# A change to a kernel

A Trainium2 kernel in Tile. Each change is traced through the code before it is run; then its result is given, and at the end why.

## The inputs

From the reference program:

~~~python
D_MODEL = 1024
BATCH = 1
SEQ = 128
DEPTH = 2
DEC_BATCH = 1
DEC_SEQ = 512
PAST_LEN = 128
GRID_W = 64
CHUNK = 64
H_A = 4
DK_A = 128
DV_A = 128
D_A = H_A * DV_A
H_B = 4
DK_B = 128
DV_B = 128
D_B = H_B * DV_B
D_MIX = D_A + D_B
D_FF = 2816
ROPE_BASE = 10000.0
EPS = 1e-6
GATE_FLOOR = 1e-12
IN_SIZES = [H_A * DK_A, H_A * DK_A, H_A * DK_A, D_A, D_A, H_B * DK_B, H_B * DK_B, D_B, D_B]
IN_OFFSETS = [int(v) for v in np.cumsum(IN_SIZES)[:-1]]
D_IN = int(sum(IN_SIZES))
kernel_name = "hybrid_hgrn2_retention_diffusion_step"
_drawn_inputs = setup_inputs
def setup_inputs(seed: int = 0) -> dict:
    key = jax.random.key(seed)
    ks = jax.random.split(key, 20)
    nrm = lambda k, shape, s: jax.random.normal(k, shape, jnp.float32) * s
    base_logit = jnp.log(2.0 ** (5.0 + jnp.arange(H_B, dtype=jnp.float32)) - 1.0)
    return {
        "x_prompt": nrm(ks[0], (BATCH, SEQ, D_MODEL), 1.0),
        "x_sample": nrm(ks[1], (DEC_BATCH, DEC_SEQ, D_MODEL), 1.0),
        "state_hgrn": nrm(ks[2], (DEC_BATCH, DEPTH, 2, H_A, DK_A, DV_A), 0.5),
        "state_ret": nrm(ks[3], (DEC_BATCH, DEPTH, 2, H_B, DK_B, DV_B), 0.5),
        "c": nrm(ks[4], (DEC_BATCH, D_MODEL), 1.0),
        "c_ctx": nrm(ks[5], (D_MODEL,), 1.0),
        "ada_w": nrm(ks[6], (DEPTH, D_MODEL, 6 * D_MODEL), 0.5 * D_MODEL ** -0.5),
        "ada_b": nrm(ks[7], (DEPTH, 6 * D_MODEL), 0.02),
        "norm_mix": 1.0 + nrm(ks[8], (DEPTH, D_MODEL), 0.05),
        "norm_ffn": 1.0 + nrm(ks[9], (DEPTH, D_MODEL), 0.05),
        "w_in": nrm(ks[10], (DEPTH, D_MODEL, D_IN), D_MODEL ** -0.5),
        "hgrn_lb_logits": nrm(ks[11], (DEPTH, 2, H_A * DK_A), 1.0),
        "hgrn_norm": 1.0 + nrm(ks[12], (DEPTH, D_A), 0.05),
        "ret_decay_logit": base_logit[None, None, :] + nrm(ks[13], (DEPTH, 2, H_B), 0.1),
        "ret_norm": 1.0 + nrm(ks[14], (DEPTH, D_B), 0.05),
        "w_out": nrm(ks[15], (DEPTH, D_MIX, D_MODEL), D_MIX ** -0.5),
        "w_up": nrm(ks[16], (DEPTH, D_MODEL, 2 * D_FF), D_MODEL ** -0.5),
        "w_down": nrm(ks[17], (DEPTH, D_FF, D_MODEL), D_FF ** -0.5),
        "norm_final": 1.0 + nrm(ks[18], (D_MODEL,), 0.05),
    }
def setup_inputs(seed=0):
    import zlib
    import numpy as np
    out = dict(_drawn_inputs(seed))
    spreads = {}
    factors = {'state_hgrn': 8.0, 'hgrn_norm': 5.598, 'ret_norm': 5.716, 'norm_ffn': 3.683}
    for name, (base, spread) in spreads.items():
        noise = np.random.default_rng([zlib.crc32(name.encode()), seed]).standard_normal(out[name].shape)
        drawn = base * np.exp(spread * noise) if base else spread * noise
        out[name] = __import__('jax').numpy.asarray(drawn.astype(out[name].dtype))
    for name, factor in factors.items():
        out[name] = (out[name] * factor).astype(out[name].dtype)
    return out
~~~

## The kernel

This version passes the check below. Parts that the changes do not touch are left out, as marked.

~~~python
import math
from contextlib import ExitStack
import numpy as np
import concourse.bass as bass
import concourse.tile as tile
from concourse import mybir
from concourse._compat import with_exitstack
F32 = mybir.dt.float32
F32R = mybir.dt.float32r
I32 = mybir.dt.int32
AF = mybir.ActivationFunctionType
ALU = mybir.AluOpType
AX = mybir.AxisListType
P = 128
DM = 1024
KT = DM // P
NT = 5
TOK = NT * P
HALF = TOK // 2
DEPTH = 2
NH = 4
DIN = 9 * 512
DFF = 2816
NF = DFF // P
EPS = 1e-6
FLOOR = 1e-12
OFF = {n: i * 512 for i, n in enumerate(["qa", "zf", "zb", "ia", "ga", "qb", "kb", "vb", "gb"])}
RAW_BUFS = 3
W_BUFS = 4
B_BUFS = 13
CH = (11, 11)
LATE = "r2"
LIM = (1, 1)
ORDER = ["h0", "a0", "h1", "b0", "r0", "h2", "r1", "a1", "b1", "r2", "h3", "r3"]
LAG = (5.3, 4.0)
ACC0 = -25.0
ACC1 = -25.0
Q_TAB = 2.6
KD = 2
FAST = (0, 1, 3)
CUT = 256
OUT_ORDER = [(2, 0), (3, 0), (2, 1), (3, 1), (2, 2), (2, 3), (2, 4), (3, 2), (3, 3), (3, 4)]
Q_SCAN = 2.65
Q_ADA = (3.0, 2.0, 4.0)
ADP_BUFS = 2
def view(t, off, dims):
    return bass.AP(t.tensor, t.offset + off, [list(t.ap[0])] + [list(d) for d in dims])
class Stream:
    def __init__(self, net, slots):
        self.net, self.slots = net, slots
        self.loaded = self.split = self.used = 0
        self.raw, self.ready = {}, {}
    def load(self):
        src, kk, nn = self.slots[self.loaded]
        raw = self.net.rawp.tile([P, 1024], F32, tag="raw", name="raw")
        self.net.nc.sync.dma_start(out=raw[:, :kk * nn].rearrange("p (k n) -> p k n", k=kk), in_=src)
        self.raw[self.loaded] = (raw, kk, nn)
        self.loaded += 1
    def cut(self):
        net, nc = self.net, self.net.nc
        raw, kk, nn = self.raw.pop(self.split)
        n = kk * nn
        hi = net.whp.tile([P, 1024], F32R, tag="wh", name="wh")
        lo = net.wlp.tile([P, 1024], F32R, tag="wl", name="wl")
        nc.scalar.copy(hi[:, :n], raw[:, :n])
        nc.vector.tensor_tensor(lo[:, :n], raw[:, :n], hi[:, :n].bitcast(F32), op=ALU.subtract)
        self.ready[self.split] = (hi[:, :n].rearrange("p (k n) -> p k n", k=kk),
                                  lo[:, :n].rearrange("p (k n) -> p k n", k=kk))
        self.split += 1
    def pump(self):
        while True:
            if self.split < self.loaded and self.split < self.used + W_BUFS:
                self.cut()
            elif self.loaded < len(self.slots) and self.loaded < self.split + RAW_BUFS:
                self.load()
            else:
                return
    def get(self, i):
        assert i < self.split, (i, self.split)
        return self.ready.pop(i)
    def take(self, n):
        return [self.get(self.used + j) for j in range(n)]
    def done(self, n=1, pump=True):
        self.used += n
        if pump:
            self.pump()
class Net:
    def __init__(self, ctx, tc, a, o):
        self.tc, self.nc, self.a, self.o = tc, tc.nc, a, o
        pool = lambda n, b, **k: ctx.enter_context(tc.tile_pool(name=n, bufs=b, **k))
# ... lines 91 to 107 left out
    def B(self, name, dt=F32):
        return self.Bp.tile([P, 1280], dt, tag="B", name=name)
    def ON(self, name, dt=F32):
        return self.onp.tile([P, 1280], dt, tag="on", name=name)
    def ps(self, name):
        return self.psp.tile([P, 1024], F32, tag="ps", name=name)
    def sm(self, name, n):
        return self.smp.tile([P, n], F32, tag="sm%d" % n, name=name)
    def run(self, main, quanta):
        for cost in main:
            self.clock += cost
            while self.pend and self.pend[0][0] <= self.clock:
                self.flush1()
            for lane, q in quanta.items():
                self.acc[lane] = self.acc.get(lane, 0.0) + cost
                while self.acc[lane] >= q:
                    self.acc[lane] -= q
                    self.step(lane)
    def step(self, lane):
        lst = self.lane[lane]
        if lst:
            try:
                next(lst[0][1])
            except StopIteration:
                self.finished.add(lst.pop(0)[0])
    def finish(self, lane, *names):
        lst = self.lane[lane]
        while any(n not in self.finished for n in names):
            self.step(lane)
    def drain(self, lane):
        lst = self.lane[lane]
        while lst:
            self.step(lane)
    def setup(self):
        nc, a = self.nc, self.a
        C = self.const
        self.x = C.tile([P, NT, DM], F32, name="x")
        self.ident = C.tile([P, P], F32, name="ident")
        self.onesr = C.tile([P, P], F32R, name="onesr")
        self.mask = C.tile([P, 5, P], I32, name="mask")
        self.rope = C.tile([P, 2, 512], F32, name="rope")
        self.ncol = C.tile([P, 8], F32, name="ncol")
        self.Dm = C.tile([P, DEPTH, NH, P], F32, name="Dm")
        self.cols = C.tile([P, 64], F32, name="cols")
        self.adab = C.tile([P, 96], F32, name="adab")
        self.lbc = C.tile([P, 2, 8], F32, name="lbc")
        self.oml = C.tile([P, 2, 8], F32, name="oml")
        self.gt = C.tile([P, 5, 16], F32, name="gt")
        self.hp = C.tile([P, 16], F32, name="hp")
        self.ep = C.tile([P, 16], F32, name="ep")
        self.ssq = C.tile([P, NT, 4], F32, name="ssq")
        self.modc = C.tile([P, DEPTH, 2, 2, 2, 8], F32, name="modc")
# ... lines 160 to 163 left out
        sr = self.B("sr", F32R)
        self.srv = sr[:, :1024].rearrange("p (k n) -> p k n", k=KT)
        nc.gpsimd.memset(self.hp, -0.5)
        nc.gpsimd.memset(sr[:, :1024].bitcast(F32), 0.0)
# ... lines 168 to 177 left out
        self.lgx = C.tile([P, 16], F32, name="lgx")
# ... lines 179 to 182 left out
        self.sTt = C.tile([P, 16], F32, name="sTt")
# ... lines 184 to 188 left out
        self.sel = C.tile([P, 2], F32, name="sel")
        nc.vector.tensor_tensor(self.sel, self.ident[:, 0:2], self.ident[:, 2:4], op=ALU.add)
    def setup_cols(self):
        nc, R1 = self.nc, self.R1
        pt = self.ps("pt")
        nc.tensor.transpose(pt[:, :64], R1[:64, :P], self.ident[:64, :64])
        nc.tensor.transpose(pt[:, 128:224], R1[:96, P:2 * P], self.ident[:96, :96])
        nc.vector.tensor_copy(self.cols, pt[:, :64])
        nc.vector.tensor_copy(self.adab, pt[:, 128:224])
    def setup_lb(self):
        nc = self.nc
        V = nc.vector
        L0, L1 = self.cols[:, 48:56], self.cols[:, 56:64]
        m = self.sm("m", 8)
        V.tensor_tensor(m, L0, L1, op=ALU.max)
        d = self.sm("d", 16)
        V.tensor_tensor(d[:, :8], L0, m, op=ALU.subtract)
        V.tensor_tensor(d[:, 8:], L1, m, op=ALU.subtract)
        e = self.sm("e", 16)
        nc.gpsimd.tensor_tensor(e, self.ep, d, op=ALU.pow)
        return lambda: self.setup_lb2(e)
    def setup_lb2(self, e):
        V = self.nc.vector
        s = self.sm("s", 8)
        V.tensor_tensor(s, e[:, :8], e[:, 8:], op=ALU.add)
        V.reciprocal(s, s)
        p = self.sm("p", 16)
        V.tensor_tensor(p[:, :8], e[:, :8], s, op=ALU.mult)
        V.tensor_tensor(p[:, 8:], e[:, 8:], s, op=ALU.mult)
        V.tensor_tensor(p[:, 8:], p[:, 8:], p[:, :8], op=ALU.add)
        for l in range(2):
            V.tensor_tensor(self.lbc[:, l], p[:, 8 * l:8 * l + 8], p[:, :8], op=ALU.subtract)
            V.tensor_scalar(self.lbc[:, l], self.lbc[:, l], 0.0, 1.0, op0=ALU.max, op1=ALU.min)
            V.tensor_scalar(self.oml[:, l], self.lbc[:, l], -1.0, 1.0, op0=ALU.mult, op1=ALU.add)
    def ret_tables(self):
        nc, a = self.nc, self.a
        V = nc.vector
        lgx, dtri = self.lgx, self.ON("dtri")
        nc.scalar.dma_start(out=dtri[:, :512], in_=a["dtri"])
        onef = self.adp.tile([P, 512], F32, tag="ad", name="onef")
# ... lines 229 to 231 left out
        nx = self.sm("nx", 16)
        self.pin(V.tensor_scalar(nx, lgx, -1.0, None, op0=ALU.mult))
        na = self.sm("na", 16)
        V.tensor_tensor(na, lgx, nx, op=ALU.min)
# ... lines 236 to 238 left out
        z = self.sm("z", 16)
        V.tensor_scalar(z, u, 2.0, None, op0=ALU.add)
        V.reciprocal(z, z)
        V.tensor_tensor(z, z, u, op=ALU.mult)
        lg = self.const.tile([P, 16], F32, name="lg")
        w = self.const.tile([P, 3, 16], F32, name="w")
        V.tensor_tensor(w[:, 0], z, z, op=ALU.mult)
        K = 9
        V.tensor_scalar(w[:, 1], w[:, 0], 1.0 / (2 * K + 1), 1.0 / (2 * K - 1), op0=ALU.mult, op1=ALU.add)
        for k in range(K - 1, 0, -1):
            V.tensor_tensor(w[:, 1], w[:, 1], w[:, 0], op=ALU.mult)
            V.tensor_scalar(w[:, 1], w[:, 1], 1.0 / (2 * k - 1), None, op0=ALU.add)
            if k % 2:
                yield
        V.tensor_tensor(w[:, 1], w[:, 1], z, op=ALU.mult)
        V.tensor_scalar(w[:, 2], nx, 0.0, None, op0=ALU.max)
        V.scalar_tensor_tensor(w[:, 1], w[:, 1], 2.0, w[:, 2], op0=ALU.mult, op1=ALU.add)
        V.tensor_scalar(lg, w[:, 1], -1.0, None, op0=ALU.mult)
        for n in range(5):
            V.tensor_scalar(self.gt[:, n], lg, self.ncol[:, n:n + 1], None, op0=ALU.mult)
        yield
        t = self.ON("dmt")
        nc.scalar.activation(self.gt, self.gt, AF.Exp)
        for l in range(DEPTH):
            for h in range(NH):
                cf, cb = l * 8 + h, l * 8 + 4 + h
# ... lines 265 to 267 left out
                V.tensor_tensor(u[:, 256:512], u[:, 0:256], dtri[:, 256:512], op=ALU.mult)
                V.tensor_tensor(self.Dm[:, l, h], u[:, 256:384], u[:, 384:512], op=ALU.add)
                yield
    def pin(self, ins):
        return self.tc.keep_in_program_order(ins)
    def load_x(self, t):
        a = self.a
        src = a["x_prompt"].rearrange("b t d -> (b t) d") if t == 0 else \
            a["x_sample"].rearrange("b (n p) d -> (b n) p d", p=P)[t - 1]
        self.nc.sync.dma_start(out=self.x[:, t], in_=src)
    def mod_fin(self, l, m):
        V = self.nc.vector
        base = 48 * l + 24 * m
        for c in range(2):
            G, S = self.modc[:, l, m, 0, c], self.modc[:, l, m, 1, c]
            V.tensor_tensor(S, S, self.adab[:, base:base + 8], op=ALU.add)
            V.tensor_tensor(G, G, self.adab[:, base + 8:base + 16], op=ALU.add)
            ng = self.cols[:, 16 * m + 8 * l:16 * m + 8 * l + 8]
            V.scalar_tensor_tensor(G, G, 1.0, ng, op0=ALU.add, op1=ALU.mult)
    def ada_first(self):
        nc, a = self.nc, self.a
        V = nc.vector
        raws, xn, rs, xt = [], {}, {}, {}
        def load(i):
            col = (1 - i % 2) * 1024 + (i // 2) * 512
            for j in range(4):
                w = self.B("adw")
                nc.sync.dma_start(out=w[:, :1024].rearrange("p (k n) -> p k n", k=2),
                                  in_=a["ada_w"][0, 2 * j * P:(2 * j + 2) * P, col:col + 512].rearrange(
                                      "(k p) n -> p k n", p=P))
                raws.append(w)
        pr, pc, row, cuts = {}, {}, {}, {}
        def cut(i, j):
            w = raws[4 * i + j]
            if i < 2 or j == 2:
                hi, lo = self.whp.tile([P, 1024], F32R, tag="wh", name="ahi"), \
                    self.wlp.tile([P, 1024], F32R, tag="wl", name="alo")
            else:
                hi, lo = self.ON("ahi", F32R)[:, :1024], self.ON("alo", F32R)[:, :1024]
            nc.scalar.copy(hi, w[:, :1024])
            V.tensor_tensor(lo, w[:, :1024], hi.bitcast(F32), op=ALU.subtract)
            cuts[i, j] = hi, lo
        def mm(i, j0, j1):
            if j0 == 0:
                pr[i] = self.ps("pr")
            for k in range(2 * j0, 2 * j1):
                sl = slice(k % 2 * 512, k % 2 * 512 + 512)
                if i in FAST:
                    for n, wv in enumerate(cuts[i, k // 2]):
                        nc.tensor.matmul(pr[i][:, :512], self.srv[:, k], wv[:, sl],
                                         start=k == 0 and n == 0, stop=k == KT - 1 and n == 1)
                else:
                    nc.tensor.matmul(pr[i][:2, :512], self.sT[:, :, k], raws[4 * i + k // 2][:, sl],
                                     start=k == 0, stop=k == KT - 1)
            if j1 == 4:
                nr = 4 if i in FAST else 2
                row[i] = self.adp.tile([P, 512], F32, tag="ad", name="row")
                nc.scalar.copy(row[i][:nr, :512], pr[i][:nr, :512])
        def rt(i):
            nr = 4 if i in FAST else 2
            pc[i] = self.ps("pc")
            for q in range(4):
                nc.tensor.matmul(pc[i][:, 2 * q:2 * q + 2], row[i][:nr, q * P:(q + 1) * P], self.sel[:nr],
                                 start=True, stop=True)
        def fin(i):
            k0 = i // 2 * 4
            dst = self.modc[:, 0, 0, i % 2, :, k0:k0 + 4]
            bias = self.adab[:, 8 * (1 - i % 2) + k0:8 * (1 - i % 2) + k0 + 4]
            V.tensor_tensor(dst, pc[i][:, :8].rearrange("p (k c) -> p c k", c=2),
                            bias.unsqueeze(1).to_broadcast([P, 2, 4]), op=ALU.add)
            if i % 2 == 0:
                V.scalar_tensor_tensor(dst, dst, 1.0, self.cols[:, k0:k0 + 4].unsqueeze(1).to_broadcast([P, 2, 4]),
                                       op0=ALU.add, op1=ALU.mult)
        def sq(t):
            xn[t] = self.ON("xn")
            self.sq(t, 0, DM, 0, xn[t])
            rs[t] = self.rstd(t, 1)
        def xs(t):
            V.tensor_scalar(xn[t][:, :DM], self.x[:, t], rs[t], None, op0=ALU.mult)
        def tr(t):
            xt[t] = self.norm_b(t, xn[t])
        def xc(t):
            pt, xt[t] = xt[t], self.B("xt")
            nc.scalar.copy(xt[t][:, :DM], pt)
        def views(t, hf):
            k0 = 4 * hf
            return (xt[t][:, :DM].rearrange("p (k n) -> p k n", k=KT)[:, k0:k0 + 4],
                    *(self.hT[:, d, k0:k0 + 4, t * P:(t + 1) * P] for d in range(2)))
        def full(t, hf, kd=KD):
            k0, c = 4 * hf, 0 if t == 0 else 1
            f, hi, lo = views(t, hf)
            G, S = (self.modc[:, 0, 0, w, c, k0:k0 + 4] for w in range(2))
            for k in range(4):
                if k >= kd:
                    nc.scalar.activation(f[:, k], f[:, k], AF.Identity, bias=S[:, k:k + 1], scale=G[:, k:k + 1])
                else:
                    V.tensor_scalar(f[:, k], f[:, k], G[:, k:k + 1], S[:, k:k + 1], op0=ALU.mult, op1=ALU.add)
        def split(t, hf):
            f, hi, lo = views(t, hf)
            nc.scalar.copy(hi, f)
            V.tensor_tensor(lo, f, hi.bitcast(F32), op=ALU.subtract)
# ... lines 369 to 443 left out
    def ada_chunk(self, l, col, alloc, sink):
        nc, a = self.nc, self.a
        acc = alloc("acc")
        for k in range(KT):
            w = self.adp.tile([P, 512], F32, tag="ad", name="adw")
# ... lines 449 to 462 left out
                def sink(acc):
                    yield
                    pc = self.ps("pc")
                    for j in range(8):
                        nc.tensor.transpose(pc[:, j * P:(j + 1) * P], acc[:, j * P:(j + 1) * P], self.ident)
                    nc.vector.tensor_reduce(self.modc[:, l, m, 1 - which, :, hf * 4:hf * 4 + 4],
                                            pc.rearrange("p (c k n) -> p c k n", c=2, k=4), axis=AX.X, op=ALU.add)
                    yield
                yield from self.ada_chunk(l, 3072 * m + which * 1024 + hf * 512, alloc, sink)
        self.mod_fin(l, m)
    def ada_gate(self, l, m, alloc, out):
# ... lines 474 to 480 left out
        for hf in range(2):
# ... lines 482 to 494 left out
            yield from self.ada_chunk(l, col0 + hf * 512, alloc, sink)
    def sq(self, t, c0, n, slot, junk):
        self.nc.scalar.activation(junk[:, :n], self.x[:, t, c0:c0 + n], AF.Square,
                                  accum_out=self.ssq[:, t, slot:slot + 1])
    def rstd(self, t, parts):
        nc = self.nc
        ss = self.ssq[:, t, 0:1]
        if parts > 1:
            tot = self.sm("tot", 1)
            nc.vector.tensor_reduce(tot, self.ssq[:, t, 0:parts], axis=AX.X, op=ALU.add)
            ss = tot
        ms = self.sm("ms", 1)
        nc.vector.tensor_scalar(ms, ss, 1.0 / DM, EPS, op0=ALU.mult, op1=ALU.add)
        rs = self.sm("rs", 1)
        nc.gpsimd.tensor_tensor(rs, ms, self.hp[:, :1], op=ALU.pow)
        return rs
    def norm_b(self, t, xn):
        pt = self.ps("pt")
        for k in range(KT):
            self.nc.tensor.transpose(pt[:, k * P:(k + 1) * P], xn[:, k * P:(k + 1) * P], self.ident)
        return pt
    def norm_c(self, t, src, l, m):
# ... lines 517 to 522 left out
        G, S = self.modc[:, l, m, 0, c], self.modc[:, l, m, 1, c]
        hi, lo = self.hT[:, 0, :, t * P:(t + 1) * P], self.hT[:, 1, :, t * P:(t + 1) * P]
# ... lines 525 to 532 left out
    def new_hT(self):
        self.hT = self.hTp.tile([P, 2, KT, TOK], F32R, tag="hT", name="hT")
    def ws(self, *evacs, mid=None, order=None):
        n = len(evacs)
        slots = [None] * n
        pss = [None] * n
        cut = CUT if mid or order else HALF
        mm = self.nc.tensor.matmul
        base = self.W.used
        def part(u, hf, k0, k1):
            hi, lo = slots[u]
            sl = slice(cut, TOK) if hf else slice(0, cut)
            o = pss[u][:, 512 - cut + sl.start:512 - cut + sl.stop]
            for k in range(k0, k1):
                h_hi, h_lo = self.hT[:, 0, k, sl], self.hT[:, 1, k, sl]
                mm(o, hi[:, k], h_hi, start=k == 0, stop=False)
                mm(o, hi[:, k], h_lo, start=False, stop=False)
                mm(o, lo[:, k], h_hi, start=False, stop=k == KT - 1)
        if order is None:
            order = [(u, hf, 4 * q, 4 * q + 4) for hf in range(2) for u in range(n) for q in range(2)]
        for i, op in enumerate(order):
            if callable(op):
                op()
                continue
            u, hf, k0, k1 = op
            while mid and hf and self.pend:
                self.flush1()
            if pss[u] is None:
                pss[u] = self.ps("gw")
                slots[u] = self.W.get(base + u)
            part(u, hf, k0, k1)
            if mid and i == 1:
                self.W.pump()
            if hf == 1 and k1 == KT:
                self.W.done()
                evacs[u](pss[u][:, 512 - cut:512 - cut + TOK].rearrange("p (a b) -> p a b", a=2))
            yield 5.1e-3 * (TOK - cut if hf else cut)
    def as_(self, ksrc, nslots, groups, evac, pump=True):
        slots = self.W.take(nslots)
        ks = [(s, j) for s, (hi, lo) in enumerate(slots) for j in range(hi.shape[1])]
        mm = self.nc.tensor.matmul
        nk = len(ks)
        for g in groups:
            ps = self.ps("ga")
            for gi, t in enumerate(g):
                o = ps[:, 256 * gi:256 * gi + 256]
                for i, (s, j) in enumerate(ks):
                    hi, lo = slots[s]
                    a_hi, a_lo = ksrc(i, t)
                    mm(o, a_hi, hi[:, j], start=i == 0, stop=False)
                    mm(o, a_hi, lo[:, j], start=False, stop=False)
                    mm(o, a_lo, hi[:, j], start=False, stop=i == nk - 1)
                    if i % 4 == 3 and i != nk - 1:
                        yield 1.31
                if gi != len(g) - 1:
                    yield 1.31
            if g is groups[-1]:
                self.W.done(nslots, pump)
            evac(g, ps)
            yield 1.31
    def h_src(self, i, t):
        return self.hT[:, 0, i, t * P:(t + 1) * P], self.hT[:, 1, i, t * P:(t + 1) * P]
    def v_unit(self, name):
        v = self.B(name)
        v5 = v.rearrange("p (t n) -> p t n", t=NT)
        def evac(g, ps):
            n = len(g)
            self.nc.scalar.copy(v5[:, g[0]:g[0] + n], ps[:, :256 * n].rearrange("p (t n) -> p t n", t=n))
        yield from self.as_(self.h_src, 2, [[0, 1, 2, 3], [4]], evac)
        return v5
    def hgrn_gemm(self, l, h, first, mid, lim):
        nc = self.nc
        st = {}
        F = st["F"] = self.B("F").rearrange("p (d t) -> p d t", d=2)
        KK = st["KK"] = self.B("KK").rearrange("p (d t) -> p d t", d=2)
        def gate(di, fd, kd):
            lb = self.lbc[:, l, 4 * di + h:4 * di + h + 1]
            om = self.oml[:, l, 4 * di + h:4 * di + h + 1]
            def evac(ps):
                v3 = lambda x: x.rearrange("p (a b) -> p a b", a=2)
                nc.scalar.activation(v3(F[:, fd]), ps, AF.Sigmoid)
                nc.scalar.activation(v3(KK[:, kd]), ps, AF.Sigmoid, scale=-1.0)
                nc.scalar.activation(F[:, fd], F[:, fd], AF.Identity, bias=lb, scale=om)
                nc.scalar.mul(KK[:, kd], KK[:, kd], om)
            return evac
# ... lines 618 to 622 left out
        QS = st["QS"] = self.B("QS").rearrange("p (d t) -> p d t", d=2)
        def evq(ps):
            q = QS[:, 0].rearrange("p (a b) -> p a b", a=2)
            nc.scalar.activation(q, ps, AF.Sigmoid)
            nc.vector.tensor_tensor(q, q, ps, op=ALU.mult)
# ... lines 628 to 631 left out
        else:
            yield from self.ws(evq)
        return st
    def hgrn_chain(self, l, h, st, vref, on):
        nc = self.nc
        V = nc.vector
        F, KK, QS = st["F"], st["KK"], st["QS"]
        V.tensor_scalar(F, F, FLOOR, None, op0=ALU.max)
        V.tensor_tensor(QS[:, 1], KK[:, 0], KK[:, 1], op=ALU.add)
        QQ = self.B("QQ").rearrange("p (d t) -> p d t", d=2)
        V.tensor_tensor(QQ, F, QS[:, 0:1].to_broadcast([P, 2, TOK]), op=ALU.mult)
        yield
        A = self.B("A")
        A5 = A[:, :TOK].rearrange("p (i t) -> p i t", i=NT)
        def lview(b):
            return [[2 * b, TOK // (2 * b)], [TOK + b, 2], [1, b]]
        def xcopy(b):
            X = self.B("X")
            xd = [[2 * b, TOK // (2 * b)], [b, 2], [1, b]]
            nc.scalar.copy(view(X, 0, xd), view(QQ, 0, lview(b)))
            nc.scalar.copy(view(X, TOK, xd), view(KK, 0, lview(b)))
            return X
        pd = self.ps("pd")
        for i in range(NT):
            nc.tensor.matmul(pd[:, i * P:(i + 1) * P], QS[:, 1, i * P:(i + 1) * P], QS[:, 0, i * P:(i + 1) * P],
                             start=True, stop=True)
        X = xcopy(1)
        nc.scalar.copy(A[:, :TOK], pd[:, :TOK])
        yield
        for lev in range(7):
# ... lines 662 to 670 left out
            if lev < 6:
                X = xcopy(2 * b)
# ... lines 673 to 675 left out
            if b < 32:
                V.copy_predicated(A5, self.mask[:, lev:lev + 1].to_broadcast([P, NT, P]), p5)
            else:
                for s0 in range(0, P, b):
                    t0 = s0 ^ b
                    nc.scalar.copy(A5[s0:s0 + b, :, t0:t0 + b], p5[s0:s0 + b, :, t0:t0 + b])
            yield
        T128 = self.smp.tile([P, 2, NT], F32, tag="t128", name="T128")
        V.tensor_copy(T128, view(F, 0, [[TOK, 2], [P, NT]]))
        S = self.B("S")
        S8 = S[:, :1024].rearrange("p (d j n) -> p d j n", d=2, j=4)
        nc.sync.dma_start(out=S8[:, :, 0], in_=self.a["state_hgrn"][0, l, :, h].rearrange("d k v -> k d v"))
        pk = self.ps("pk")
        order = [(0, 0), (0, 1), (0, 2), (0, 3), (1, 0), (1, 4), (1, 3), (1, 2)]
        for j, (d, i) in enumerate(order):
            nc.tensor.transpose(pk[:, j * P:(j + 1) * P], KK[:, d, i * P:(i + 1) * P], self.ident)
        kT = self.B("kT")
# ... lines 693 to 695 left out
        pu = self.ps("pu")
        for j, (d, i) in enumerate(order):
            nc.tensor.matmul(pu[:, j * P:(j + 1) * P], kT[:, j * P:(j + 1) * P], v5[:, i, hc:hc + P],
                             start=True, stop=True)
# ... lines 700 to 703 left out
        for i in range(NT):
            o = po[:, i * P:(i + 1) * P]
            nc.tensor.matmul(o, A5[:, i], v5[:, i, hc:hc + P], start=True, stop=i == 0)
            if i:
                nc.tensor.matmul(o, QQ[:, 1, i * P:(i + 1) * P], S8[:, 0, i - 1], start=False, stop=False)
                nc.tensor.matmul(o, QQ[:, 0, i * P:(i + 1) * P], S8[:, 1, 4 - i], start=False, stop=True)
        yield
        self.head_out(po[:, :TOK], A[:, TOK:], on, hc)
    def states(self, S, S8, pu, oname, l, h, dec):
        nc = self.nc
        for j in range(3):
            for d in range(2):
                i = (j + 1) if d == 0 else (4 - j)
                nc.vector.scalar_tensor_tensor(S8[:, d, j + 1], S8[:, d, j], dec(d, i),
                                               pu[:, (4 * d + j + 1) * P:(4 * d + j + 2) * P],
                                               op0=ALU.mult, op1=ALU.add)
        so = S[:, 1024:1280].rearrange("p (d n) -> p d n", d=2)
        nc.scalar.copy(so, pu.rearrange("p (d j n) -> p d j n", d=2, j=4)[:, :, 0])
        nc.scalar.dma_start(out=self.o[oname][0, l, :, h].rearrange("d k v -> k d v"), in_=so)
    def head_out(self, src, junk, on, hc):
        nc = self.nc
        ss = self.sm("hs", 16)
        for i in range(NT):
            nc.scalar.activation(junk[:, i * P:(i + 1) * P], src[:, i * P:(i + 1) * P], AF.Square,
                                 accum_out=ss[:, i:i + 1])
        nc.vector.tensor_scalar(ss[:, 5:10], ss[:, 0:5], 1.0 / P, EPS, op0=ALU.mult, op1=ALU.add)
        nc.gpsimd.tensor_tensor(ss[:, 10:15], ss[:, 5:10], self.hp[:, :5], op=ALU.pow)
        nc.vector.tensor_tensor(on[:, :, hc:hc + P], src.rearrange("p (i n) -> p i n", i=NT),
                                ss[:, 10:15].unsqueeze(2).to_broadcast([P, NT, P]), op=ALU.mult)
    def ret_gemm(self, l, h):
        nc = self.nc
        QR = self.B("QR").rearrange("p (d t) -> p d t", d=2)
        for d in range(2):
            def evac(ps, d=d):
                o = QR[:, d].rearrange("p (a b) -> p a b", a=2)
                if d == 0:
                    nc.scalar.copy(o, ps)
                else:
                    nc.scalar.mul(o, ps, float(np.float32(P ** -0.5)))
            yield from self.ws(evac)
        return QR
    def ret_chain(self, l, h, QR, vref, on):
        nc = self.nc
        V = nc.vector
        SW = self.B("SW")
# ... lines 749 to 756 left out
        V.tensor_tensor(sw, sw, Sb, op=ALU.mult)
        V.tensor_tensor(qs, qs, sw, op=ALU.add)
        yield
        yield
        A = self.B("Ar")
# ... lines 762 to 768 left out
        S = self.B("Sr")
# ... lines 770 to 781 left out
        pu = self.ps("pur")
        for j, (o, i) in enumerate([(0, 0), (0, 1), (0, 2), (0, 3), (4, 0), (4, 4), (4, 3), (4, 2)]):
            nc.tensor.matmul(pu[:, j * P:(j + 1) * P], kT[:, (o + i) * P:(o + i + 1) * P], v5[:, i, hc:hc + P],
                             start=True, stop=True)
        self.states(S, S8, pu, "o_ret", l, h, lambda d, i: g(4, cb if d else cf))
        pa = self.ps("pav")
        for i in range(NT):
            nc.tensor.matmul(pa[:, i * P:(i + 1) * P], A5[:, i], v5[:, i, hc:hc + P], start=True, stop=True)
        O = self.B("O")
# ... lines 791 to 794 left out
        for i in range(1, NT):
            nc.tensor.matmul(pi[:, (i - 1) * P:i * P], QR[:, 0, i * P:(i + 1) * P], S8[:, 0, i - 1],
                             start=True, stop=True)
            nc.tensor.matmul(pi[:, (i + 3) * P:(i + 4) * P], QR[:, 0, i * P:(i + 1) * P], S8[:, 1, 4 - i],
                             start=True, stop=True)
        V.scalar_tensor_tensor(O[:, P:TOK], pi[:, :512], g(0, cf), O[:, P:TOK], op0=ALU.mult, op1=ALU.add)
        V.scalar_tensor_tensor(O[:, P:TOK], pi[:, 512:], g(1, cb), O[:, P:TOK], op0=ALU.mult, op1=ALU.add)
        yield
        mu = self.sm("mu", 8)
        V.tensor_reduce(mu[:, :5], o5, axis=AX.X, op=ALU.add)
        V.tensor_scalar(mu[:, :5], mu[:, :5], 1.0 / P, None, op0=ALU.mult)
        V.tensor_tensor(o5, o5, mu[:, :5].unsqueeze(2).to_broadcast([P, NT, P]), op=ALU.subtract)
        self.head_out(O[:, :TOK], A[:, TOK:], on, hc)
    def mixer(self, l, mid):
        self.on = []
        self.g_m = []
        vr, on = {}, {}
        for i, op in enumerate(ORDER):
            k, j = op[0], int(op[1])
            if k in "ab":
                vr.setdefault(op, [None])[0] = yield from self.v_unit("v" + k)
                continue
            lim = LIM[0 if k == "h" else 1]
            nm = "ab"[k == "r"] + str(j // 2)
            vr.setdefault(nm, [None])
            if nm not in on:
                on[nm] = self.ON("on").rearrange("p (t n) -> p t n", t=NT)
            if k == "h":
                st = yield from self.hgrn_gemm(l, j, i == 0, mid, lim)
                ch = self.hgrn_chain(l, j, st, vr[nm], on[nm])
            else:
                while len(self.chains) > lim:
                    self.step("scan")
                QR = yield from self.ret_gemm(l, j)
                if l == 0:
                    self.finish("tab", "tables")
                ch = self.ret_chain(l, j, QR, vr[nm], on[nm])
            self.chains.append(((l, k, j), ch))
            if op == LATE:
                self.lanes.append(((l, "gm"), self.ada_gate(l, 0, self.B, self.g_m)))
        self.on = [on[n] for n in ("a0", "a1", "b0", "b1")]
        self.oT = [None] * KT
        for u in range(4):
            self.finish("scan", (l, "hr"[u // 2], 2 * (u % 2)), (l, "hr"[u // 2], 2 * (u % 2) + 1))
            yield from self.g_unit(l, u)
    def g_unit(self, l, u):
        nc = self.nc
        on = self.on[u]
        ot = []
        def tpose(ts):
            if not ot:
                ot.extend(self.B("oT", F32R).rearrange("p (d t) -> p d t", d=2) for _ in range(2))
                self.oT[2 * u:2 * u + 2] = ot
            pt = self.ps("pto")
            n = len(ts)
            for c in range(2):
                for j, t in enumerate(ts):
                    nc.tensor.transpose(pt[:, (c * n + j) * P:(c * n + j + 1) * P], on[:, t, c * P:(c + 1) * P],
                                        self.ident)
            for c in range(2):
                kt = 2 * u + c
                i = 32 + 4 * l + kt if kt < 4 else 40 + 4 * l + kt - 4
                gn = self.cols[:, i:i + 1]
                sl = slice(ts[0] * P, (ts[-1] + 1) * P)
                src = pt[:, c * n * P:(c + 1) * n * P]
                nc.scalar.mul(ot[c][:, 0, sl], src, gn)
                nc.vector.scalar_tensor_tensor(ot[c][:, 1, sl], src, gn, ot[c][:, 0, sl].bitcast(F32),
                                               op0=ALU.mult, op1=ALU.subtract)
        def evac(g, ps):
            n = len(g)
            sg = self.adp.tile([P, 512], F32, tag="ad", name="sg")
            nc.scalar.activation(sg[:, :256 * n], ps[:, :256 * n], AF.Silu)
            o = on[:, g[0]:g[0] + n]
            nc.vector.tensor_tensor(o, o, sg[:, :256 * n].rearrange("p (t n) -> p t n", t=n), op=ALU.mult)
            self.flushT()
            self.pendT.append(lambda: tpose(g))
        yield from self.as_(self.h_src, 2, [[0, 1], [2, 3], [4]], evac)
    def flushT(self):
        while self.pendT:
            self.pendT.pop(0)()
    def x_add(self, gates, n0, t, ps, slot):
        nc = self.nc
        g = gates[0 if t == 0 else 1][:, n0:n0 + 256]
        tmp = self.adp.tile([P, 512], F32, tag="ad", name="xa")
        nc.vector.tensor_tensor(tmp[:, :256], ps, g, op=ALU.mult)
        xs = self.x[:, t, n0:n0 + 256]
        nc.vector.tensor_tensor(xs, xs, tmp[:, :256], op=ALU.add)
        if slot is not None:
            self.sq(t, n0, 256, slot, tmp[:, 256:])
    def w_out(self, l):
        self.finish("ada", (l, "gm"))
        def src(i, t):
            return self.oT[i][:, 0, t * P:(t + 1) * P], self.oT[i][:, 1, t * P:(t + 1) * P]
        for n in range(2):
            def evac(g, ps):
                t, = g
                self.flushT()
                self.x_add(self.g_m, 256 * n, t, ps[:, :256], n)
            yield from self.as_(src, 2, [[t] for t in range(NT)], evac)
        if l == 0:
            self.finish("ada", (0, "cf"))
        self.new_hT()
        def evac2(n, t, ps):
            self.x_add(self.g_m, 256 * n, t, ps[:, :256], n)
            if n == 3:
                self.add_norm(t, l, 1)
        yield from self.as2(src, OUT_ORDER, evac2)
    def as2(self, ksrc, order, evac):
        slots = self.W.take(4)
        mm = self.nc.tensor.matmul
        for n, t in order:
            ps = self.ps("ga")
            o = ps[:, :256]
            for i in range(KT):
                hi, lo = slots[2 * (n - 2) + i // 4]
                j = i % 4
                a_hi, a_lo = ksrc(i, t)
                mm(o, a_hi, hi[:, j], start=i == 0, stop=False)
                mm(o, a_hi, lo[:, j], start=False, stop=False)
                mm(o, a_lo, hi[:, j], start=False, stop=i == KT - 1)
                if i == 3:
                    yield 1.31
            if t == NT - 1:
                self.W.done(2, n == 2)
            evac(n, t, ps)
            yield 1.31
    def add_norm(self, t, l, m):
        xn = self.ON("xn")
        nc, rs = self.nc, self.rstd(t, 4)
        nc.vector.tensor_scalar(xn[:, :DM], self.x[:, t], rs, None, op0=ALU.mult)
        self.pend.append((self.clock + LAG[m], t, xn, l, m))
    def flush1(self):
        _, t, xn, l, m = self.pend.pop(0)
        self.norm_c(t, self.norm_b(t, xn), l, m)
    def ffn(self, l, mid):
        nc = self.nc
        self.g_f = []
        self.lanes.append(((l, "gf"), self.ada_gate(l, 1, self.ON, self.g_f)))
        if l + 1 < DEPTH:
            for m in range(2):
                self.lanes.append(((l + 1, "c", m), self.ada_cols(l + 1, m, self.ON)))
        for ci, nch in enumerate(CH):
            last = ci == len(CH) - 1
            act = []
            def pair():
                st = {}
                def eg(ps):
                    st["sg"] = self.B("sgf")
                    nc.scalar.activation(st["sg"][:, :TOK].rearrange("p (a b) -> p a b", a=2), ps, AF.Silu)
                def eu(ps):
                    sg = st["sg"]
                    at = self.B("act", F32R).rearrange("p (d t) -> p d t", d=2)
                    fv = sg[:, TOK:]
                    nc.vector.tensor_tensor(fv.rearrange("p (a b) -> p a b", a=2),
                                            sg[:, :TOK].rearrange("p (a b) -> p a b", a=2), ps, op=ALU.mult)
                    nc.scalar.copy(at[:, 0], fv)
                    nc.vector.tensor_tensor(at[:, 1], fv, at[:, 0].bitcast(F32), op=ALU.subtract)
                    act.append(at)
                return eg, eu
            evs = [e for f in range(nch) for e in pair()]
            if ci == 0:
                yield from self.ws(*evs[:3], mid=mid)
                evs = evs[3:]
            for e in evs:
                yield from self.ws(e)
            def src(i, t):
                return act[i][:, 0, t * P:(t + 1) * P], act[i][:, 1, t * P:(t + 1) * P]
            if ci == 0:
                self.finish("ada", (l, "gf"))
            for n in range(4):
                fin = last and n == 3
                if fin and l + 1 < DEPTH:
                    self.drain("ada")
                    self.new_hT()
                def evac(g, ps):
                    t, = g
                    self.x_add(self.g_f, 256 * n, t, ps[:, :256], n if last else None)
                    if fin:
                        if l + 1 < DEPTH:
                            self.add_norm(t, l + 1, 0)
                        else:
                            self.final(t)
                yield from self.as_(src, -(-nch // 4), [[t] for t in range(NT)], evac,
                                    not (fin and l + 1 < DEPTH))
    def final(self, t):
        nc = self.nc
        if t == 0:
            self.nf = self.ON("nf")
            src = self.a["norm_final"]
            nc.sync.dma_start(out=self.nf[:, :DM], in_=bass.AP(src.tensor, 0, [[0, P], [1, DM]]))
        y = self.B("y")
        rs = self.rstd(t, 4)
        dst = self.a_out(t)
        step = DM if t < NT - 1 else DM // 2
        for c in range(0, DM, step):
            sl = slice(c, c + step)
            nc.vector.scalar_tensor_tensor(y[:, sl], self.x[:, t, sl], rs, self.nf[:, sl], op0=ALU.mult, op1=ALU.mult)
            nc.sync.dma_start(out=dst[:, sl], in_=y[:, sl])
    def a_out(self, t):
        if t == 0:
            return self.o["o_prompt"].rearrange("b t d -> (b t) d")
        return self.o["o_sample"].rearrange("b (n p) d -> (b n) p d", p=P)[t - 1]
    def slots(self):
        a = self.a
        out = []
        def ws(w, c):
            out.append((w[:, c:c + P].rearrange("(k p) n -> p k n", p=P), KT, P))
        def as_(w, r0, nk, c):
            for k in range(0, nk, 4):
                kk = min(4, nk - k)
                r = r0 + k * P
                out.append((w[r:r + kk * P, c:c + 256].rearrange("(k p) n -> p k n", p=P), kk, 256))
        for l in range(DEPTH):
            wi, wo, wu, wd = a["w_in"][l], a["w_out"][l], a["w_up"][l], a["w_down"][l]
            for op in ORDER:
                k, j = op[0], int(op[1])
                if k in "ab":
                    as_(wi, 0, KT, OFF["ia" if k == "a" else "vb"] + 256 * j)
                for nm in {"h": ("zf", "zb", "qa"), "r": ("qb", "kb")}.get(k, ()):
                    ws(wi, OFF[nm] + P * j)
            for u in range(4):
                as_(wi, 0, KT, OFF["gb" if u // 2 else "ga"] + 256 * (u % 2))
            for n in range(4):
                as_(wo, 0, KT, 256 * n)
            f0 = 0
            for nch in CH:
                for f in range(f0, f0 + nch):
                    ws(wu, f * P)
                    ws(wu, DFF + f * P)
                for n in range(4):
                    as_(wd, f0 * P, nch, 256 * n)
                f0 += nch
        return out
    def build(self):
        nc = self.nc
        self.W = Stream(self, self.slots())
        self.boot = ExitStack()
        self.boot.enter_context(self.tc.manual_schedule())
        self.setup()
        self.boot_order = self.ada_first()
        self.lane["tab"].append(("tables", self.ret_tables()))
        self.lanes.append(((0, "cf"), self.ada_cols(0, 1, self.ON)))
        self.acc["ada"] = ACC0
        self.acc["tab"] = ACC1
        mid = False
        for l in range(DEPTH):
            self.run(self.mixer(l, mid), {"scan": Q_SCAN, "ada": Q_ADA[0], "tab": Q_TAB})
            self.run(self.w_out(l), {"ada": Q_ADA[1]})
            self.run(self.ffn(l, True), {"ada": Q_ADA[2]})
            mid = True
@with_exitstack
def tile_backbone(ctx: ExitStack, tc: tile.TileContext, a, o):
    Net(ctx, tc, a, o).build()
_INS = ["x_prompt", "x_sample", "state_hgrn", "state_ret", "c", "c_ctx", "ada_w", "ada_b", "norm_mix", "norm_ffn",
        "w_in", "hgrn_lb_logits", "hgrn_norm", "ret_decay_logit", "ret_norm", "w_out", "w_up", "w_down", "norm_final"]
_OUTS = [("o_prompt", (1, 128, 1024)), ("o_sample", (1, 512, 1024)),
         ("o_hgrn", (1, 2, 2, 4, 128, 128)), ("o_ret", (1, 2, 2, 4, 128, 128))]
def _consts():
    f = np.float32
    i = np.arange(P)
    mask = np.zeros((P, 5, P), np.int32)
    for lev in range(5):
        b = 1 << lev
        same = (i[:, None] // (2 * b)) == (i[None, :] // (2 * b))
        opp = ((i[:, None] // b) % 2) != ((i[None, :] // b) % 2)
        mask[:, lev] = same & opp
    quarter = 32
# ... lines 1062 to 1064 left out
    for q in range(4):
        pos = (t // 64 if q < 2 else t % 64).astype(f)
        ang = (pos[None, :] * inv[:, None]).astype(f)
        rope[32 * q:32 * q + 32, 0] = np.cos(ang)
        rope[32 * q:32 * q + 32, 1] = np.sin(ang) * f(-1.0 if q % 2 == 0 else 1.0)
    d = (i[None, :] - i[:, None]).astype(f)
    dtri = np.stack([np.maximum(d, 0), np.maximum(-d, 0), (d >= 0).astype(f), (d <= 0).astype(f)], 1)
    ncol = np.zeros((P, 8), f)
    for n, v in enumerate((i + 1, P - i, P - 1 - i, i, np.full(P, P))):
        ncol[:, n] = v
    return {"ident": np.eye(P, dtype=f), "mask": mask.reshape(P, -1), "rope": rope.reshape(P, -1),
            "dtri": np.ascontiguousarray(dtri.reshape(P, -1)), "ncol": ncol}
def kernel(**inputs):
    import concourse.bacc as _bacc
    from concourse.bass_utils import run_bass_kernel_spmd as _run
    nc = _bacc.Bacc("TRN2", target_bir_lowering=False, num_devices=1)
    arrays = {n: np.ascontiguousarray(inputs[n]) for n in _INS}
    arrays.update(_consts())
    a = {n: nc.dram_tensor("in_" + n, v.shape, mybir.dt.from_np(v.dtype), kind="ExternalInput").ap()
         for n, v in arrays.items()}
    o = {n: nc.dram_tensor(n, s, F32, kind="ExternalOutput").ap() for n, s in _OUTS}
    with tile.TileContext(nc) as tc:
        tile_backbone(tc, a, o)
    r = _run(nc, [{"in_" + n: v for n, v in arrays.items()}], core_ids=[0])
    return tuple(r.results[0][n] for n, _ in _OUTS)
~~~

## The check

Each version is built for the chip and then run in the instruction-level simulator with its race detector on. The run must end, and the outputs must be finite and agree with the reference within bounds. A version can fail by a data race, a semaphore race, a deadlock, NaN or inf, wrong values, a read of memory that it has not written, or a refusal by the build. The simulator fills memory that was never written with NaN and refuses most reads of bytes that still belong to an earlier tile. Tile gives a tile its slot at its first write; tiles of one tag take their slots in the order in which the code first writes them, while other ready work may be reordered; a deadlock over slots is found when the kernel is built.

## Change 1, to the kernel above

~~~diff
--- before.py
+++ after.py
@@ -39,7 +39,6 @@
 KD = 2
 FAST = (0, 1, 3)
 CUT = 256
-OUT_ORDER = [(2, 0), (3, 0), (2, 1), (3, 1), (2, 2), (2, 3), (2, 4), (3, 2), (3, 3), (3, 4)]
 Q_SCAN = 2.65
 Q_ADA = (3.0, 2.0, 4.0)
 ADP_BUFS = 2
@@ -874,53 +873,74 @@
             self.pendT.pop(0)()
     def x_add(self, gates, n0, t, ps, slot):
         nc = self.nc
-        g = gates[0 if t == 0 else 1][:, n0:n0 + 256]
+        g = gates[0 if t == 0 else 1][:, n0:n0 + 512]
         tmp = self.adp.tile([P, 512], F32, tag="ad", name="xa")
-        nc.vector.tensor_tensor(tmp[:, :256], ps, g, op=ALU.mult)
-        xs = self.x[:, t, n0:n0 + 256]
-        nc.vector.tensor_tensor(xs, xs, tmp[:, :256], op=ALU.add)
+        nc.vector.tensor_tensor(tmp, ps, g, op=ALU.mult)
+        xs = self.x[:, t, n0:n0 + 512]
+        nc.vector.tensor_tensor(xs, xs, tmp, op=ALU.add)
         if slot is not None:
-            self.sq(t, n0, 256, slot, tmp[:, 256:])
+            self.sq(t, n0, 512, slot, tmp)
     def w_out(self, l):
         self.finish("ada", (l, "gm"))
         def src(i, t):
             return self.oT[i][:, 0, t * P:(t + 1) * P], self.oT[i][:, 1, t * P:(t + 1) * P]
-        for n in range(2):
-            def evac(g, ps):
-                t, = g
-                self.flushT()
-                self.x_add(self.g_m, 256 * n, t, ps[:, :256], n)
-            yield from self.as_(src, 2, [[t] for t in range(NT)], evac)
+        def evac(t, ps):
+            self.x_add(self.g_m, 0, t, ps, 0)
+        yield from self.cols_512(src, KT, 0, evac, self.flushT)
         if l == 0:
             self.finish("ada", (0, "cf"))
         self.new_hT()
-        def evac2(n, t, ps):
-            self.x_add(self.g_m, 256 * n, t, ps[:, :256], n)
-            if n == 3:
-                self.add_norm(t, l, 1)
-        yield from self.as2(src, OUT_ORDER, evac2)
-    def as2(self, ksrc, order, evac):
-        slots = self.W.take(4)
+        def evac2(t, ps):
+            self.x_add(self.g_m, 512, t, ps, 1)
+            self.add_norm(t, l, 1)
+        yield from self.cols_512(src, KT, 4, evac2)
+    def cols_512(self, ksrc, nk, held, evac, early=None):
         mm = self.nc.tensor.matmul
-        for n, t in order:
-            ps = self.ps("ga")
-            o = ps[:, :256]
-            for i in range(KT):
-                hi, lo = slots[2 * (n - 2) + i // 4]
-                j = i % 4
+        sizes = [nk % 2] * (nk % 2) + [2] * (nk // 2)
+        pss = [None] * 3
+        def part(t, k0, slot):
+            hi, lo = slot
+            if pss[t // 2] is None:
+                pss[t // 2] = self.ps("ga")
+            o = pss[t // 2][:, t % 2 * 512:t % 2 * 512 + 512]
+            for j in range(hi.shape[1]):
+                i = k0 + j
                 a_hi, a_lo = ksrc(i, t)
                 mm(o, a_hi, hi[:, j], start=i == 0, stop=False)
                 mm(o, a_hi, lo[:, j], start=False, stop=False)
-                mm(o, a_lo, hi[:, j], start=False, stop=i == KT - 1)
-                if i == 3:
-                    yield 1.31
-            if t == NT - 1:
-                self.W.done(2, n == 2)
-            evac(n, t, ps)
-            yield 1.31
+                mm(o, a_lo, hi[:, j], start=False, stop=i == nk - 1)
+            return o, 0.68 * hi.shape[1]
+        k = 0
+        for kk in sizes[:len(sizes) - held]:
+            slot, = self.W.take(1)
+            outs = []
+            for t in range(NT):
+                o, cost = part(t, k, slot)
+                outs.append(o)
+                if t == NT - 1:
+                    self.W.done()
+                    k += kk
+                if k == nk:
+                    for u in range(NT):
+                        evac(u, outs[u])
+                if early and t == 1:
+                    early()
+                    early = None
+                yield cost
+        if not held:
+            return
+        slots = self.W.take(held)
+        for t in range(NT):
+            for i, slot in enumerate(slots):
+                o, cost = part(t, k + 2 * i, slot)
+                if t == NT - 1:
+                    self.W.done()
+                if i == held - 1:
+                    evac(t, o)
+                yield cost
     def add_norm(self, t, l, m):
         xn = self.ON("xn")
-        nc, rs = self.nc, self.rstd(t, 4)
+        nc, rs = self.nc, self.rstd(t, 2)
         nc.vector.tensor_scalar(xn[:, :DM], self.x[:, t], rs, None, op0=ALU.mult)
         self.pend.append((self.clock + LAG[m], t, xn, l, m))
     def flush1(self):
@@ -961,21 +981,19 @@
                 return act[i][:, 0, t * P:(t + 1) * P], act[i][:, 1, t * P:(t + 1) * P]
             if ci == 0:
                 self.finish("ada", (l, "gf"))
-            for n in range(4):
-                fin = last and n == 3
+            for n in range(2):
+                fin = last and n == 1
                 if fin and l + 1 < DEPTH:
                     self.drain("ada")
                     self.new_hT()
-                def evac(g, ps):
-                    t, = g
-                    self.x_add(self.g_f, 256 * n, t, ps[:, :256], n if last else None)
+                def evac(t, ps):
+                    self.x_add(self.g_f, 512 * n, t, ps, n if last else None)
                     if fin:
                         if l + 1 < DEPTH:
                             self.add_norm(t, l + 1, 0)
                         else:
                             self.final(t)
-                yield from self.as_(src, -(-nch // 4), [[t] for t in range(NT)], evac,
-                                    not (fin and l + 1 < DEPTH))
+                yield from self.cols_512(src, nch, 4 if fin else 0, evac)
     def final(self, t):
         nc = self.nc
         if t == 0:
@@ -983,7 +1001,7 @@
             src = self.a["norm_final"]
             nc.sync.dma_start(out=self.nf[:, :DM], in_=bass.AP(src.tensor, 0, [[0, P], [1, DM]]))
         y = self.B("y")
-        rs = self.rstd(t, 4)
+        rs = self.rstd(t, 2)
         dst = self.a_out(t)
         step = DM if t < NT - 1 else DM // 2
         for c in range(0, DM, step):
@@ -1004,6 +1022,13 @@
                 kk = min(4, nk - k)
                 r = r0 + k * P
                 out.append((w[r:r + kk * P, c:c + 256].rearrange("(k p) n -> p k n", p=P), kk, 256))
+        def c512(w, r0, nk, c):
+            k = 0
+            while k < nk:
+                kk = 2 - (nk - k) % 2
+                r = r0 + k * P
+                out.append((w[r:r + kk * P, c:c + 512].rearrange("(k p) n -> p k n", p=P), kk, 512))
+                k += kk
         for l in range(DEPTH):
             wi, wo, wu, wd = a["w_in"][l], a["w_out"][l], a["w_up"][l], a["w_down"][l]
             for op in ORDER:
@@ -1014,15 +1039,15 @@
                     ws(wi, OFF[nm] + P * j)
             for u in range(4):
                 as_(wi, 0, KT, OFF["gb" if u // 2 else "ga"] + 256 * (u % 2))
-            for n in range(4):
-                as_(wo, 0, KT, 256 * n)
+            for n in range(2):
+                c512(wo, 0, KT, 512 * n)
             f0 = 0
             for nch in CH:
                 for f in range(f0, f0 + nch):
                     ws(wu, f * P)
                     ws(wu, DFF + f * P)
-                for n in range(4):
-                    as_(wd, f0 * P, nch, 256 * n)
+                for n in range(2):
+                    c512(wd, f0 * P, nch, 512 * n)
                 f0 += nch
         return out
     def build(self):
~~~

### Trace

1. The hunks in order.
- `OUT_ORDER` is removed.
- `x_add` goes from 256 to 512 columns. The junk output of `sq` becomes all of `tmp` (tag "ad").
- `w_out` makes two `cols_512` calls, `held` 0 and 4, on ssq slots 0 and 1.
- `as2` is replaced by `cols_512`: three "ps" tiles, 512-wide outputs, new `take`/`done` counts.
- `add_norm` and `final` call `rstd(t, 2)`.
- `ffn` loops n over 0..1 and calls `cols_512(src, nch, 4 if fin else 0, evac)`.
- `slots` gains `c512` for w_out and w_down.

2. Do slot sizes agree? With nk=8, `kk = 2 - (nk - k) % 2` gives 2,2,2,2, and `sizes` is [] + [2]*4. With nk=11, `c512` gives kk=1 at k=0, then 2 at k=1,3,5,7,9. `sizes` is [1]+[2]*5. Both lists match. The largest slot is 2×512=1024 elements, which fits `raw`, `hi` and `lo` of [P,1024]. Rows `f0*P + k*P` pair with `act[i]`, where i is local to the chunk.

3. The `held`=0 path, nk=8. `take(1)` pops slot `used`. At t=0, k=0, i runs 0,1 with start at i=0. At t=4 `part` runs with the old k, then `done()` and `k += kk`. So `k == nk` is true only at t=4 of the last slot, when `outs` has five entries. On that slot i runs 6,7 and stop falls on i=7. For nk=11 the k values are 0,1,3,5,7,9 and end at 11.

4. The `held`=4 path. For w_out, `sizes[:0]` is empty and k=0. `take(4)` asserts `used+3 < split`. The first call ended with `done()` pumping, and `cut` runs while `split < used + W_BUFS`, so four slots are ready. `k + 2*i` gives 0,2,4,6. For ffn with fin, `sizes[:2]` is [1,2], k reaches 3, `k == nk` stays false, and the held slots start at 3,5,7,9 and end at i=10 with stop. Four `done()` calls at t=4 balance `take(4)`. At the end of layer 1, `loaded < len(self.slots)` stops loading, and all remaining slots are still cut.

5. Do interleaved accumulation groups clear each other? Tile t writes `pss[t//2][:, t%2*512 : +512]`, which is 512 fp32 or one 2 KiB bank. The Trainium skill, "PSUM — Partial Sum Buffer", states that a start clears the written-bits of only the bank holding the output, and that one matmul may fill one bank. Five groups occupy five separate banks with one start each. Same-bank reads by VectorE are ordered by Tile's dependency on the writes.

6. Is `self.oT` written before it is read? `g_unit` leaves the last `tpose([4])` of u=3 in `pendT`. That call writes columns 512:640 of `oT[6]` and `oT[7]`. The earlier flushes inside `evac` ran `tpose([0,1])`, so the list entries are already set. `early()` fires after t=1 of the first slot, which reads only i=0,1. The reads of i=6,7 are traced three slots later, after the write.

7. PSUM slots. A "ps" tile is [P,1024] fp32, 4 KiB, two banks, so eight banks hold at most four. The pool's bufs are in the omitted lines of `__init__` and cannot be read. The new code keeps three "ga" tiles open, so four slots are needed wherever another tile is first written in between. The places where that happens follow.

8. First w_out call, assuming four slots. `pss[0]` opens, then "pto" is written and freed by its ScalarE and VectorE readers. `pss[1]` and `pss[2]` open. For l=0 the ada lane no longer holds (0,"cf") here: a lane steps only its first entry, and (0,"cf") was appended ahead of (0,"gm"), which `finish` has run out. Its printed sink does `pc = self.ps("pc")`, transposes and `tensor_reduce` within one step, so where it does run beside three open ga tiles, `pc` takes the fourth slot and is freed by an instruction that needs no ga tile. The `ada_gate` sink is left out. In w_out it is finished by `finish("ada", (l, "gm"))`, and in ffn by `finish("ada", (l, "gf"))` before any `cols_512`.

9. Second w_out call. With the held loop, `pss` tiles open lazily at t=0,2,4. `evac2(t)` traces the reader right after each group. `flush1` runs `norm_b` with "pt": one t costs 4×1.36=5.44, above LAG[1]=4.0, so flushes interleave. At t=3, `pss[1]` is open, `pss[0]` has had both readers traced, and "pt" needs one more. At most one unfinished ga tile plus "pt" is required here.

10. ffn with fin, l=0. The first two slots open all three tiles before the held loop. `drain("ada")` has emptied the lane. `add_norm(0)` is queued with lag 5.3; the append happens before that step's cost is added, so the flush comes about 5.44 later, after `evac(1)` is traced. The clock passes 5.3 at four yields: (0,3), (1,0), (1,1), (1,2). So the first flush precedes (1,3) and `evac(1)`, which corrects the previous sentence. All three ga tiles are then open and "pt" is the fourth tile. It needs bufs of 4. The omitted `norm_c` reads `pt`; its printed operands `hT` and `modc` do not depend on later ga matmuls, because the old hT's readers, the up matmuls, are earlier. With three slots this point would deadlock, since the transposes would wait on `evac(1)`.

11. B-pool pressure, `B_BUFS = 13`. In ffn, 11 `act` tiles are live when the `cols_512` calls start; in the `fin` call only the 8 that the held slots read stay live until t=4. In `final`, `y = self.B("y")` is taken per t and freed by its DMA, so at least two slots are spare. The ada lanes in ffn allocate through `self.ON`. In w_out there are 8 `oT` tiles plus the gate tiles. `norm_c` may allocate more; it already ran while these were live, and its allocation is left out.

12. Weight slots. `done()` after `part(4, k+2i)` makes `cut` write a new "wh" tile. With `split < used + 4`, the slot freed is the one whose last matmul was just traced. The ScalarE copy waits on the load of `raw` and on the users of the old "wh" tile, all already traced, and needs nothing later. The removed `pump=False` delayed cuts, which affects order only.

13. `x_add`. `tmp` [P,512] is fully written by the multiply and read by the add. `sq` then overwrites it, and Tile orders that write after the read. One PSUM input per VectorE instruction is used. Gate columns `n0:n0+512` reach 1024, the extent the old n=3 read covered. In the five-evac burst, ADP_BUFS=2 rotates, each `tmp` freed by its own add or `sq`. No lane step falls inside the burst; whether `ada_chunk` holds an "ad" tile across a yield is left out.

14. ssq. Slot 0 is written for columns 0:512 for every t, and slot 1 for 512:1024 just before `rstd(t, 2)` reduces `0:2`. In ffn only `last` writes them. The sum covers DM=1024 columns. Summation order over k is unchanged.

15. Weighing. Indices, start and stop flags, slot counts and first reads all close on printed lines. The riskiest new access is "pt" or "pc" written while three ga tiles are open. It fits in eight banks, and the reader traced in the same step, `tensor_reduce` for `pc`, frees it. The residual risk is a slot deadlock if the unseen pool depth is below four. The forecast is a pass.

Verdict before the run: it passes the check (chance of passing: 77 in 100).

### Result

The version passed the check. It also gave the right result on a Trainium2 chip.

## Why change 1 passed

A near version read memory that it had not written, or went out of bounds:

~~~text
RuntimeError: Attempt to read data for sbuf tensor oT_4159 (id: 406) accessed memory that's potentially conflicting with
  - hl_3888 (line 108, id: 391)
~~~

From that version to this one:

~~~diff
--- before.py
+++ after.py
@@ -886,7 +886,6 @@
             return self.oT[i][:, 0, t * P:(t + 1) * P], self.oT[i][:, 1, t * P:(t + 1) * P]
         def evac(t, ps):
-            self.flushT()
             self.x_add(self.g_m, 0, t, ps, 0)
-        yield from self.cols_512(src, KT, 0, evac)
+        yield from self.cols_512(src, KT, 0, evac, self.flushT)
         if l == 0:
             self.finish("ada", (0, "cf"))
@@ -896,5 +895,5 @@
             self.add_norm(t, l, 1)
         yield from self.cols_512(src, KT, 4, evac2)
-    def cols_512(self, ksrc, nk, held, evac):
+    def cols_512(self, ksrc, nk, held, evac, early=None):
         mm = self.nc.tensor.matmul
         sizes = [nk % 2] * (nk % 2) + [2] * (nk // 2)
@@ -925,4 +924,7 @@
                     for u in range(NT):
                         evac(u, outs[u])
+                if early and t == 1:
+                    early()
+                    early = None
                 yield cost
         if not held:
~~~

The most fragile point is the deferred transpose. `g_unit` ends with `self.pendT.append(lambda: tpose(g))`, so `tpose([4])` of u=3 is still pending when `w_out` starts. It alone writes columns 512:640 of `oT[6]` and `oT[7]`.

The rule comes from the code and the check: those bytes must be written before a matmul reads them, or they still belong to an earlier tile. The kernel before the change called `self.flushT()` in `evac` after t=0, ahead of the t=4 reads. In `cols_512` with `held` 0, `evac` runs only under `if k == nk:`, after all matmuls, including t=4 with i=6,7.

The near version left the flush in `evac`, so it came after the read. Its message fits this: a read of `oT_4159` conflicts with `hl_3888`. The message gives no columns. The read is likely `oT[6]` at 512:640, and `hl_3888` is likely an earlier "B" tile.

The passing version runs `early()` under `if early and t == 1:` in the first slot (i=0,1), three slots before i=6,7, and Tile orders the read after the write. The near version on a chip: not run; stale operands would likely spoil the last token tile.

The trace in hindsight. Step 6 decided it: it traced the pending `tpose([4])` and closed it with `early()`. Step 15 ranked PSUM depth as the riskiest point, but the near version failed at the point of step 6.

Step 10's "after `evac(1)` is traced" is false: four yields of 1.36 reach 5.44 ≥ 5.3 after (1,2), before `evac(1)`. The step corrected itself.

Steps 7, 8, 10, 11, 12 and 13 rested on left-out pool depths, `norm_c` or `ada_chunk`. Step 12's "affects order only" was a guess. Step 8 skipped the `ada_cols` lanes live during ffn's `held` 0 calls. The pass settles these doubts: no slot deadlock. Step 10's three-slot deadlock was not run and does not follow: Tile may reorder ready work, and the matmuls of (1,3) and `evac(1)` do not depend on "pt", so they can run first and free `pss[0]`. Step 7's "four slots are needed" is unproven for the same reason.

To carry over. When a loop reorder moves an evacuation callback to after all matmuls, list the deferred writes that callback used to flush (here `flushT`), and check that each is still traced before the first matmul that reads its columns.
